# A change to a kernel

A Trainium2 kernel in raw Bass. Each change is traced through the code before it is run; then its result is given, and at the end why.

## The inputs

From the reference program:

~~~python
D_MODEL = 1024
BATCH = 1
SEQ = 512
DEPTH = 2
CHUNK = 64
N_MIXERS = 2
N_RWKV = (DEPTH + 1) // 2
N_MLSTM = DEPTH // 2
EPS = 1e-6
NEG = -1e30
RW_HEAD = 64
RW_HEADS = D_MODEL // RW_HEAD
LORA_W = 64
LORA_A = 64
LORA_G = 160
RW_SEGS = (D_MODEL, LORA_W, D_MODEL, D_MODEL, LORA_A, LORA_G)
RW_IN = sum(RW_SEGS)
GN_EPS = 64e-5
ML_HEADS = 8
ML_QK = D_MODEL // 2 // ML_HEADS
ML_V = D_MODEL // ML_HEADS
ML_QKW = 2 * ML_HEADS * ML_QK
ML_VW = ML_HEADS * ML_V
ML_IN = ML_QKW + 2 * ML_VW + 2 * ML_HEADS
CONV_W = 4
GATE_CAP = 15.0
D_FF = -(-(8 * D_MODEL) // (3 * 256)) * 256
N_RET_LAYERS = (DEPTH + 1) // 2
N_MLA_LAYERS = DEPTH // 2
ROPE_BASE = 10000.0
NORM_EPS = 1e-6
RET_HEADS = 4
RET_QK_DIM = D_MODEL // RET_HEADS
RET_V_DIM = 2 * RET_QK_DIM
RET_WIDTH = RET_HEADS * RET_V_DIM
RET_CHUNK = 128
MLA_HEADS = 16
MLA_NOPE = 128
MLA_ROPE = 64
MLA_V = 128
Q_LORA = 3 * D_MODEL // 4
KV_LORA = D_MODEL // 4
MLA_WIDTH = MLA_HEADS * MLA_V
Q_BLOCK = 128
PLE_DIM = 256
def setup_inputs(seed=0):
    out = dict(first_inputs(seed))
    for name, value in second_inputs(seed + 1).items():
        if name != "x":
            out[name + "_2"] = value
    return out
def setup_inputs(seed=0):
    import zlib
    import numpy as np
    out = dict(_drawn_inputs(seed))
    spreads = {}
    factors = {'rw_w2': 8.0,
     'rw_a0': 7.294,
     'rw_k_k': 6.302,
     'rw_k_a': 4.843,
     'rw_gn_w': 5.672,
     'rw_gn_b': 7.45,
     'ml_conv_b': 8.0,
     'ml_b_i': 23.401,
     'ml_hn_w': 4.421,
     'post_norm_g_2': 2.753,
     'ret_gn_g_2': 3.352,
     'mla_q_norm_g_2': 5.86,
     'mla_kv_norm_g_2': 3.603}
    for name, (base, spread) in spreads.items():
        noise = np.random.default_rng([zlib.crc32(name.encode()), seed]).standard_normal(out[name].shape)
        drawn = base * np.exp(spread * noise) if base else spread * noise
        out[name] = __import__('jax').numpy.asarray(drawn.astype(out[name].dtype))
    for name, factor in factors.items():
        out[name] = (out[name] * factor).astype(out[name].dtype)
    return out
~~~

## The kernel

This version passes the check below. Parts that the changes do not touch are left out, as marked.

~~~python
from contextlib import ExitStack
import numpy as np
import concourse.bass as bass
from concourse import mybir
F32 = mybir.dt.float32
F32R = mybir.dt.float32r
I32 = mybir.dt.int32
ALU = mybir.AluOpType
ACT = mybir.ActivationFunctionType
AX_X = mybir.AxisListType.X
P = 128
T = 512
D = 1024
KD = D // P
# ... lines 15 to 18 left out
SLOT = 2048
# ... lines 20 to 41 left out
        self.sem, self.n = sem, 0
# ... lines 43 to 60 left out
class Chip:
    def __init__(self, nc, ctx, io):
        self.nc, self.ctx, self.io = nc, ctx, io
# ... lines 64 to 74 left out
        self.ring = self.keep("ring", [P, SLOTS, SLOT])
# ... lines 76 to 133 left out
    def load(self, sp, b):
# ... lines 135 to 137 left out
        sp.dma_start(self.ring[:, s, :], self.io["stream"][b]).then_inc(self.w_full[s], 16)
# ... lines 139 to 157 left out
    def pe_features(self, pe, b0, u0, n, kt, rhs, before=None, split=None):
# ... lines 159 to 195 left out
    def pe_tokens(self, pe, b0, u0, n, kt, lhs, before=None, split=None):
# ... lines 197 to 228 left out
    def pe_long(self, pe, b0, u0, tiles, halves, kt, rhs, before=None, split=None):
        per = 2 * halves
# ... lines 231 to 265 left out
    def __init__(self, chip, b0, n, offset=None):
# ... lines 267 to 285 left out
    def wait(self, pe, b, i=0):
        pe.wait_ge(self.rest.sem, self.rest.of(self.place(b)) + 4 * i)
# ... lines 288 to 291 left out
    def __init__(self, chip, src, dst, tiles, gain, shift=None, bank=4, rstd=None, squares=None,
                 high=None, low=None, rooted=False):
# ... lines 294 to 345 left out
        sem = self.scaled[0] if self.shift or self.high else self.normed[0]
# ... lines 347 to 364 left out
    def wait(self, eng, k):
        eng.wait_ge(self.normed[0], self.normed[1] + k + 1)
class Step:
    def __init__(self, chip, name, results, tally=None):
        tally = tally or chip.step_tally()
        self.name, self.sem, self.base = name, tally.sem, tally.take(results)
# ... lines 371 to 375 left out
        self.sem = tally.sem
# ... lines 377 to 381 left out
        chip.entries[chip.phase] = self
# ... lines 383 to 392 left out
        chip.tail = self
# ... lines 394 to 453 left out
        chip.entries[chip.phase] = self
    def parts(self, k):
        return self.high(k), self.low(k)
    def wait(self, pe, k):
        pe.wait_ge(self.rest.sem, self.rest.of(k))
class RawTail:
# ... lines 460 to 466 left out
        chip.tail = self
# ... lines 468 to 470 left out
        nxt, S = self.next(), len(self.scales)
# ... lines 472 to 479 left out
        nxt, S = self.next(), len(self.scales)
# ... lines 481 to 491 left out
    def sums(self, pe, first):
        S = len(self.scales)
        for i in range(S):
            pe.wait_ge(self.added.sem, self.added.of(S * (KD - 3) + i))
            pe.matmul(self.c.bank[first + i][:, :], self.c.ones[:, :], self.acc[:, i, :], start=True, stop=False)
            pe.wait_ge(self.squared.sem, self.squared.of(S * (KD - 1) + i))
            pe.matmul(self.c.bank[first + i][:, :], self.c.ones[:, :], self.sq[:, i, (KD - 1) % 2, :],
# ... lines 499 to 514 left out
def ada_finish(chip, dve, first, last, biased, one_plus):
    dve.tensor_tensor(chip.mod[:, first:last], chip.mod[:, first:last], chip.v("ada_b")[:, first:last], ALU.add)\
       .then_inc(biased.sem, 1)
    dve.wait_ge(biased.sem, biased.of(0))
    for n in range(KD, 96, 24):
        if first <= n < last:
# ... lines 521 to 537 left out
        chip.floor = chip.top
# ... lines 539 to 550 left out
def rwkv_project(chip):
    chip.limit = SBUF
# ... lines 553 to 574 left out
    order = {s: n for n, s in enumerate("rkwavg")}
# ... lines 576 to 604 left out
    def tensor(pe):
# ... lines 606 to 632 left out
        def first(k, n):
            return three(pe, chip.pair(u_r + n // 2)[n % 2][:, :], parts[n // 2], k, slice(n % 2 * P, (n % 2 + 1) * P),
                         moving("r")(k), k == 0, k == KD - 1)
        for k in range(KD - 2):
            ready("r")(k)
            for n in range(4):
# ... lines 639 to 641 left out
                first(k, n)
            if k == 2:
                shift_block(3)
        for n in range(4):
            for k in range(KD - 2, KD):
                if n == 0:
                    ready("r")(k)
                mm = first(k, n)
# ... lines 650 to 923 left out
    def sync(sp, phase):
        x = chip.io["x"].rearrange("(k p) t -> p k t", p=P)
        sp.dma_start(chip.c_row[:, :], chip.io["c"].to_broadcast([P, D])).then_inc(c_in.sem, 16)
        sp.dma_start(chip.vec[:, :], chip.io["vec"]).then_inc(vec_in.sem, 16)
        for n in range(2):
            sp.dma_start(w_first[:, n, :], chip.io["first"][n]).then_inc(w_in[n].sem, 16)
        for n in range(2):
            sp.dma_start(chip.x[:, 4 * n:4 * n + 4, :], x[:, 4 * n:4 * n + 4, :]).then_inc(x_in[n].sem, 16)
        for i in range(4):
            chip.load(sp, b_sh + i)
            sp.dma_start(scales[i // 2][:, i % 2, :], chip.io["first"][2 + i]).then_inc(scale_in[i].sem, 16)
        sp.dma_start(chip.const[:, :], chip.io["const"]).then_inc(const_in.sem, 16)
# ... lines 936 to 940 left out
    def __init__(self, chip, name, per, pairs=KD):
        self.per = per
        self.step = Step(chip, "ch_" + name, per * pairs)
        self.sem = self.step.sem
    def wait(self, eng, p, k=None):
        eng.wait_ge(self.sem, self.step.of(p * self.per + (self.per - 1 if k is None else k)))
def rwkv_chunks(chip):
# ... lines 948 to 952 left out
    chip.top = chip.x_offset
# ... lines 954 to 956 left out
    chip.top = low_top
    SC.append(chip.keep("scores_1", [P, 2, NC_, 3 * CHUNK]))
    UV = [chip.keep(f"u_v_{n}", [P, NC_, 2, CHUNK]) for n in range(2)]
    ada_slot = chip.over("ada_slot", [P, SLOT], F32, chip.ring_offset)
# ... lines 961 to 974 left out
    def per(name, n, pairs=KD):
# ... lines 976 to 1001 left out
    g1_in, g1_sum = per("g1_in", 16, 2), per("g1_sum", 1, 4)
    ada_in, ada_sum = per("ada_in", 16), per("ada_sum", 2)
# ... lines 1004 to 1016 left out
    def tensor(pe):
# ... lines 1018 to 1026 left out
        def both(first, second, mm_of, steps):
            for n in range(4):
                for h in range(2):
                    for par in range(2):
                        mm = mm_of(first if par == 0 else second, par, h, 2 * n + par)
# ... lines 1032 to 1050 left out
        def outer(p, part):
            h = part
            first, second = 4 + 2 * part, 5 + 2 * part
            for n in range(4):
                for par in range(2):
                    s = system(h, 2 * n + par)
                    mm = pe.matmul(chip.bank[first + par][rows(par), n * P:(n + 1) * P]
# ... lines 1058 to 1103 left out
        def gate_tile(n, first):
            out = chip.bank[first + 1][:, :]
# ... lines 1106 to 1108 left out
            spread_heads(chip, pe, chip.bank[first][:, :], n, f.bsum).then_inc(spread_mm.sem, 1)
# ... lines 1110 to 1213 left out
    def scalar(act):
# ... lines 1215 to 1224 left out
        def gate_tile(n, first):
            gate_mm.wait(act, n)
            wu_mm.wait(act, n)
            act.activation(f.cum[:, n, :], chip.bank[first + 1][:, :], ACT.Copy, scale=chip.v("gn_w")[:, n:n + 1])\
# ... lines 1229 to 1310 left out
    def vector(dve):
# ... lines 1312 to 1340 left out
            else:
                dve.wait_ge(diagonal.sem, diagonal.of(0))
            for j in range(1, 8):
                k = 2 * (j - 1)
                if j > 1:
                    solved.wait(dve, p, k - 1)
                dve.tensor_tensor(product8[:, :, 0:j, 0:j], y_blocks[:, :, 0:j, 0:j],
                                  low_blocks[:, :, 0:j, j].unsqueeze(2).to_broadcast([64, 2, j, j]), ALU.mult)\
                   .then_inc(solved.sem, 1)
                solved.wait(dve, p, k)
                dve.tensor_reduce(y_blocks[:, :, 0:j, j], product8[:, :, 0:j, 0:j], AX_X, ALU.add)\
                   .then_inc(solved.sem, 1)
        def solve_corner(p):
            solved.wait(dve, p, 13)
            dve.tensor_tensor(product, low_all[:, 0:8, 8:16].unsqueeze(2).to_broadcast([64, 8, 8, 8]),
                              y_all[:, 8:16, 8:16].rearrange("p k j -> p j k").unsqueeze(1)
                              .to_broadcast([64, 8, 8, 8]), ALU.mult).then_inc(solved.sem, 1)
            solved.wait(dve, p, 14)
            dve.tensor_reduce(half[:, :, :], product, AX_X, ALU.add).then_inc(solved.sem, 1)
            solved.wait(dve, p, 15)
            dve.tensor_tensor(product, y_all[:, 0:8, 0:8].unsqueeze(2).to_broadcast([64, 8, 8, 8]),
                              half[:, :, :].rearrange("p k j -> p j k").unsqueeze(1).to_broadcast([64, 8, 8, 8]),
                              ALU.mult).then_inc(solved.sem, 1)
            solved.wait(dve, p, 16)
            dve.tensor_reduce(y_all[:, 0:8, 8:16], product, AX_X, ALU.add).then_inc(solved.sem, 1)
            solved.wait(dve, p, 17)
            dve.tensor_copy(square(sub[:, 0, :]), y_all.rearrange("p m j -> p j m")).then_inc(solved.sem, 1)
        def next_ada(n):
            ada_in.wait(dve, n)
            for j in range(2):
                ada_tile(chip, dve, ada_slot[:, j * D:(j + 1) * D], 3 * KD + 2 * n + j).then_inc(ada_sum.sem, 1)
        def merge(q, mm, out, dst, old, first):
            for par in range(2):
                mm.wait(dve, q, par)
                dve.tensor_tensor(dst[rows(par), :, :], bank(first + par, CHUNK)[rows(par), :, :], old[rows(par), :, :],
                                  ALU.add).then_inc(out.sem, 1)
        def mask(n):
            if n >= 3:
                gr_mm.wait(dve, n - 3)
                no_mm.wait(dve, n - 3)
            for part in range(2):
                for h in range(2):
                    s_mm.wait(dve, n, 2 * part + h)
                    dve.tensor_tensor(SC[n % 3][:, h, 4 * part:4 * part + 4, CHUNK:3 * CHUNK],
                                      bank(4 + 2 * part + h, P),
                                      chip.k("causal").unsqueeze(1).to_broadcast([P, 4, P]), ALU.mult)\
                       .then_inc(masked.sem, 1)
        def bonus_tile(n, first):
            spread_mm.wait(dve, n)
            av_mm.wait(dve, n)
            dve.tensor_tensor(f.v[:, n, :], chip.bank[first][:, :], f.v[:, n, :], ALU.mult).then_inc(bonus.sem, 1)
        def gated_tile(n, first):
            gate_out.wait(dve, n)
            biased.wait(dve, n)
            dve.tensor_tensor(f.v[:, n, :], chip.bank[first + 1][:, :], f.v[:, n, :], ALU.mult).then_inc(gated.sem, 1)
        def g1_row(n):
            g1_in.wait(dve, n // 2)
            ada_tile(chip, dve, g1_slot[:, n % 2, :], 2 * KD + n).then_inc(g1_sum.sem, 1)
        for p in range(-1, KD + 2):
            n, q, o = p + 1, p - 1, p - 2
            A, B, C = n < KD, 0 <= q < KD, 0 <= o
            solves = 0 <= p < KD
            if solves:
                solve_blocks(p)
            if C:
                y1_out.wait(dve, o)
                merge(o, y2_mm, y2_out, Y1, Y1, 2)
            if p == KD:
                bonus_tile(0, 0)
                g1_row(0)
                gated_tile(0, 0)
            if p == KD + 1:
                gated_tile(2, 0)
            if solves:
                solve_corner(p)
            if A:
                key(n)
                mask(n)
            if C:
                for par in range(2):
# ... lines 1421 to 1428 stand in the diff
            if B:
                X = XY[q % 2]
                if q:
                    t2_mm.wait(dve, q - 1)
                merge(q, x1_mm, x1_out, X1, X[:, 0, :, :], 0)
                if q:
                    wu_mm.wait(dve, q - 1)
                merge(q, y1_mm, y1_out, Y1, X[:, 1, :, :], 2)
            if p == KD:
                gated_tile(1, 4)
# ... lines 1439 to 1444 stand in the diff
            return buf[:, half_pairs * g:half_pairs * (g + 1), :]
        bonus_tile(3, 4)
        kept.wait(dve, KD - 1)
        n_out.wait(dve, KD - 1)
        wu_mm.wait(dve, KD - 1)
        for g in range(2):
            dve.tensor_tensor(part(X1, g), f.k[:, half_pairs * g:half_pairs * (g + 1), chunk(0)], decay_of(g, 0),
                              ALU.mult).then_inc(state.sem, 1)
        for c in range(1, NC_ - 1):
            new = (X1, Y1)[c % 2]
            for g in range(2):
                u = 2 * c + g
                base.wait(dve, u - 2)
                gs_mm.wait(dve, u - 2)
                dve.tensor_tensor(part(Tm, g), bank(g, CHUNK)[:, 0:half_pairs, :], part(Tm, g), ALU.add)\
                   .then_inc(grew.sem, 1)
                grew.wait(dve, u - 2)
# ... lines 1462 to 1467 stand in the diff
                bonus_tile(3 + c, 4 + 2 * (c % 2))
                gated_tile(3 + c, 4 + 2 * (c % 2))
        ada_sum.wait(dve, KD - 1)
        ada_finish(chip, dve, 3 * KD, 5 * KD, ada_biased, ada_one_plus)
    def gpsimd(pool):
        for p in range(KD):
            masked.wait(pool, p)
            if p >= 2:
                t1_mm.wait(pool, p - 2)
            for n, dst in enumerate((Lm[p % 2], systems(f.kb, p))):
                for par in range(2):
                    pool.tensor_tensor(dst[rows(par), :, :], scores_of(p, par)[:, :, 2 * CHUNK:3 * CHUNK],
                                       chip.k("levels")[rows(par), n * CHUNK:(n + 1) * CHUNK].unsqueeze(1)
                                       .to_broadcast([64, NS, CHUNK]), ALU.mult).then_inc(level.sem, 1)
                    level.wait(pool, p, 2 * n + par)
        o_out.wait(pool, KD - 1)
        r_add.wait(pool, KD - 1)
        for g in range(2):
            pool.tensor_copy(f.r[:, half_pairs * g:half_pairs * (g + 1), chunk(0)],
                             f.nkk[:, half_pairs * g:half_pairs * (g + 1), chunk(0)]).then_inc(summed.sem, 1)
        y2_mm.wait(pool, KD - 1)
        for c in range(1, NC_):
            for g in range(2):
                u = 2 * c + g
                here = slice(half_pairs * g, half_pairs * (g + 1))
                if c < NC_ - 1:
                    state.wait(pool, u - 2)
                    pool.tensor_tensor(Tm[:, here, :], (X1, Y1)[(c - 1) % 2][:, here, :], f.k[:, here, chunk(c)],
                                       ALU.add).then_inc(base.sem, 1)
                if c > 1:
                    collect(pool, u - 2)
        for g in range(2):
            collect(pool, 2 * (NC_ - 1) + g)
    def collect(pool, u):
        c, g = u // 2, u % 2
        os_out.wait(pool, u - 2)
        r = f.r[:, half_pairs * g:half_pairs * (g + 1), chunk(c)]
        pool.tensor_tensor(r, r, f.nkk[:, half_pairs * g:half_pairs * (g + 1), chunk(c)], ALU.add)\
            .then_inc(summed.sem, 1)
    def sync(sp, phase):
        sp.wait_ge(chip.phase_done, 4 * phase)
        sp.wait_ge(cleared.sem, cleared.of(2))
        wide = xy_dram.rearrange("a x s r t -> (a x s r t)").rearrange("(p n) -> p n", p=P)
        zero = XY[0][:, :, :, :].rearrange("p x s n -> p (x s n)")
        for n in range(2):
            sp.dma_start(wide[:, n * 520:(n + 1) * 520], zero[:, 0:520]).then_inc(zeros_out.sem, 16)
        def turn(p):
            masked.wait(sp, p)
            if p:
                rows_in.wait(sp, p - 1)
            for par in range(2):
                sp.dma_start(lt_dram[par, :, 0:CHUNK, :].rearrange("s r t -> r s t"),
                             scores_of(p, par)[:, :, 2 * CHUNK:3 * CHUNK]).then_inc(rows_out.sem, 16)
            rows_out.wait(sp, p)
            if p:
                solved.wait(sp, p - 1)
# ... lines 1524 to 1532 stand in the diff
            if p:
                inv_in.wait(sp, p - 1)
            else:
                sp.wait_ge(zeros_out.sem, zeros_out.of(31))
            for par in range(2):
                for n in range(2):
                    sp.dma_start(xy_dram[par, n].rearrange("s r t -> (s r t)").rearrange("(b x) -> b x", x=1040)[:, 0:1024]
                                 .rearrange("b (i t) -> b i t", t=CHUNK)[:, :, 0:16],
                                 sub[32 * par:32 * par + 32, n, 0:256].rearrange("s (i j) -> s i j", j=16))\
                      .then_inc(inv_out.sem, 16)
            inv_out.wait(sp, p)
            if p >= 2:
                y1_out.wait(sp, p - 2)
                x1_out.wait(sp, p - 2)
            for par in range(2):
                sp.dma_start(XY[p % 2][rows(par), :, :, :].rearrange("p x s n -> p (x s) n"),
                             xy_dram[par, :, :, 0:CHUNK, :].rearrange("x s r t -> r (x s) t")).then_inc(inv_in.sem, 16)
            if p + 1 < KD:
                turn(p + 1)
# ... lines 1552 to 1564 stand in the diff
    chip.limit = SBUF - 8 * SLOT
    f = chip.rwkv
    sq = chip.keep("sq", [P, 4, T])
    rows = chip.keep("gn_rows", [P, T])
    b_o, u_o = chip.take_blocks(4), chip.take_groups(4)
    z, scaled = f.k, f.v
    z_high = chip.over("z_high", [P, KD, T], F32R, f.nkk_offset)
    z_low = chip.over("z_low", [P, KD, T], F32R, f.v_offset)
    split, split_last = Split(chip, b_o, 2), Split(chip, b_o + 2, 2, offset=f.r_offset)
    tail = Tail(chip, f.kb_offset, u_o)
    x_back, g1_in = Load(chip), Load(chip)
    g1 = chip.keep("g1_weights", [P, KD // 2, D])
    g1_sum = Step(chip, "rw_g1_sum", KD // 2)
    ada_biased, ada_one_plus = Step(chip, "ada_biased", 1), Step(chip, "ada_one_plus", 0)
    mean_mm, centred, sq_done = Step(chip, "rw_mean", KD), Step(chip, "rw_centred", KD), Step(chip, "rw_sq", KD)
    var_mm, root, inverse = Step(chip, "rw_var", KD), Step(chip, "rw_root", 1), Step(chip, "rw_inverse", 1)
    with_gate_dve, with_gate_pool = Step(chip, "rw_with_gate_dve", 4), Step(chip, "rw_with_gate_pool", 4)
    spread, unit, gated = Step(chip, "rw_spread", KD), Step(chip, "rw_unit", KD), Step(chip, "rw_gated", KD)
    z_rounded, z_rest = Step(chip, "rw_z_rounded", KD), Step(chip, "rw_z_rest", KD)
    spread_bank = (4, 5, 7, 6)
    def tensor(pe):
        for n in range(KD + 2):
            if n < KD:
                if n >= 2:
                    pe.wait_ge(centred.sem, centred.of(n - 2))
                pe.matmul(chip.bank[4 + n % 2][:, :], chip.k("block_ones"), f.r[:, n, :], start=True, stop=True)\
                  .then_inc(mean_mm.sem, 1)
            if n >= 2:
                pe.wait_ge(sq_done.sem, sq_done.of(n - 2))
                sum_heads(chip, pe, chip.bank[6], n - 2, sq[:, (n - 2) % 4, :]).then_inc(var_mm.sem, 1)
        pe.wait_ge(centred.sem, centred.of(KD - 1))
        pe.wait_ge(inverse.sem, inverse.of(0))
        for n in range(KD):
            if n >= 4:
                pe.wait_ge(unit.sem, unit.of(n - 4))
            spread_heads(chip, pe, chip.bank[spread_bank[n % 4]][:, :], n, rows).then_inc(spread.sem, 1)
        for s in range(2):
            split.wait(pe, b_o + s)
            chip.wait_pair(pe, u_o + s)
        parts = [split.parts(b_o + s, KD, 2 * P) for s in range(2)]
        for k in range(KD):
            pe.wait_ge(z_rest.sem, z_rest.of(k))
            for m in range(4):
                mm = three(pe, chip.pair(u_o + m // 2)[m % 2][:, :], parts[m // 2], k, slice(m % 2 * P, (m % 2 + 1) * P),
                           (z_high[:, k, :], z_low[:, k, :]), k == 0, k == KD - 1)
                if k == KD - 1:
                    mm.then_inc(chip.gemm_done, 1)
        chip.pe_features(pe, b_o + 2, u_o + 2, 2, KD, lambda k: (z_high[:, k, :], z_low[:, k, :]), split=split_last)
        tail.tensor(pe)
    def scalar(act):
        act.dma_start(g1[:, :, :], chip.io["gains"][0, 0, 1]).then_inc(g1_in.sem, 16)
        act.dma_start(chip.x[:, :, :], chip.io["x"].rearrange("(k p) t -> p k t", p=P)).then_inc(x_back.sem, 16)
        split.high(act, b_o)
        for n in range(KD):
            act.wait_ge(centred.sem, centred.of(n))
            if n >= 4:
                act.wait_ge(var_mm.sem, var_mm.of(n - 4))
            act.activation(sq[:, n % 4, :], f.r[:, n, :], ACT.Square).then_inc(sq_done.sem, 1)
        act.wait_ge(var_mm.sem, var_mm.of(KD - 1))
        act.activation(rows[:, :], chip.bank[6][:, :], ACT.Sqrt, bias=chip.gn_eps[:, :], scale=1.0 / HEAD)\
           .then_inc(root.sem, 1)
        split.high(act, b_o + 1)
        for n in range(KD):
            act.wait_ge(gated.sem, gated.of(n))
            act.activation(z_high[:, n, :], z[:, n, :], ACT.Copy).then_inc(z_rounded.sem, 1)
            if n == 3:
                act.wait_ge(with_gate_dve.sem, with_gate_dve.of(3))
                act.wait_ge(with_gate_pool.sem, with_gate_pool.of(3))
                split_last.high(act, b_o + 2)
        split_last.high(act, b_o + 3)
        for n in range(4):
            tail.square(act, n)
        tail.next().split.high(act, tail.next().b0)
        for n in range(4, KD - 1):
            tail.square(act, n)
        tail.scalar(act)
    def gpsimd(pool):
        split.low(pool, b_o)
        for n in range(4, KD):
            pool.wait_ge(sq_done.sem, sq_done.of(n))
# ... lines 1645 to 1653 left out
    def vector(dve):
# ... lines 1655 to 1677 left out
        for n in range(KD // 2):
            ada_tile(chip, dve, g1[:, n, :], 2 * KD + KD // 2 + n).then_inc(g1_sum.sem, 1)
        dve.wait_ge(g1_sum.sem, g1_sum.of(KD // 2 - 1))
# ... lines 1681 to 1684 left out
    chip.floor = chip.base_floor
# ... lines 1686 to 1696 left out
def ffn(chip, layer):
# ... lines 1698 to 1724 left out
    if ada_next:
        ada_slot = chip.keep("ada_slot", [P, D])
        ada_sum = Step(chip, "ada_sum", 40)
# ... lines 1728 to 1740 left out
    def scalar(act):
# ... lines 1742 to 1750 left out
        for n in range(2):
            act.dma_start(gain_w[:, 4 * n:4 * n + 4, :], chip.io["gains"][layer, 1, n]).then_inc(gain_in[n].sem, 16)
# ... lines 1753 to 1760 left out
    def vector(dve):
# ... lines 1762 to 1770 left out
        def next_ada(t):
            dve.wait_ge(ada_here, 16 * (t + 1))
            ada_tile(chip, dve, ada_slot[:, :], 48 + t).then_inc(ada_sum.sem, 1)
        if ada_next:
            for n in range(KF):
                up(n // 4, n % 4)
                if n < 20:
                    next_ada(2 * n)
                    next_ada(2 * n + 1)
            dve.wait_ge(ada_sum.sem, ada_sum.of(39))
# ... lines 1781 to 1800 left out
    def sync(sp, phase):
        for n in range(KF + 2 * KD):
# ... lines 1803 to 1805 left out
            for t in (2 * n - 6, 2 * n - 5) if 3 <= n < 23 else ():
                if t:
                    sp.wait_ge(ada_sum.sem, ada_sum.of(t - 1))
                sp.dma_start(ada_slot[:, :], chip.io["ada_next"][t]).then_inc(ada_here, 16)
# ... lines 1810 to 1817 left out
def mlstm(chip):
# ... lines 1819 to 1881 left out
    def tensor(pe):
# ... lines 1883 to 1950 left out
        def out_tile(n, first, last):
            b = b_w + n // 2
            for k in range(first, last):
# ... lines 1954 to 2253 left out
class Rope:
    def __init__(self, chip, column):
        self.chip, self.column = chip, column
# ... lines 2257 to 2263 left out
    def load(self, act):
        act.dma_start(self.pos[:, :], self.chip.io["pos"].to_broadcast([P, T])).then_inc(self.pos_ready.sem, 16)
# ... lines 2266 to 2291 left out
    def wait(self, eng):
        eng.wait_ge(self.ready.sem, self.ready.of(0))
# ... lines 2294 to 2296 left out
        chip.post, self.chip, self.phase = self, chip, chip.phase
    def next(self):
        return self.chip.entries[self.phase + 1]
def retention(chip):
# ... lines 2301 to 2322 left out
    before = chip.tail
# ... lines 2324 to 2407 left out
    def scalar(act):
        rope.load(act)
        act.dma_start(fall[:, :, :], chip.io["ret_decay"].rearrange("p (h t) -> p h t", h=RH))\
# ... lines 2411 to 2552 left out
class PleEntry:
# ... lines 2554 to 2569 left out
        chip.entries[chip.phase] = self
        split.prefetched = split.swapped = True
    def tensor(self, pe):
        chip = self.c
# ... lines 2574 to 2592 left out
    def scalar(self, act):
        chip, a = self.c, self.a
        act.dma_start(self.p_in[:, :, :], chip.io["p"][self.layer].rearrange("(k p) t -> p k t", p=P))\
# ... lines 2596 to 2658 left out
    def wait(self, pe, k):
        pe.wait_ge(self.rest.sem, self.rest.of(k))
# ... lines 2661 to 2665 left out
    chip.top = chip.base_floor + 4 * 6 * KD * T
# ... lines 2667 to 2676 left out
        tail, chip.out_ready = None, added
# ... lines 2678 to 2743 left out
    before = chip.tail
# ... lines 2745 to 2781 left out
        chip.pe_features(pe, b_r, u_r, 1, KD, h_parts, split=split)
        chip.pe_features(pe, b_g, u_g, 4, KD, h_parts, split=split)
# ... lines 2784 to 3042 left out
def block_trunk(nc, io, phases):
    with ExitStack() as ctx:
        chip = Chip(nc, ctx, io)
# ... lines 3046 to 3048 left out
        for phase in phases:
            chip.begin_phase()
            first = chip.blocks
            program = phase(chip)
            programs.append(program[:4])
            syncs.append((range(first, chip.blocks), program[4] if len(program) > 4 else None))
        n_blocks = chip.blocks
        assert n_blocks == io["stream"].shape[0], (n_blocks, io["stream"].shape)
# ... lines 3057 to 3063 left out
        def _(sp):
# ... lines 3065 to 3070 left out
            for k in range(KD):
                sp.wait_ge(chip.out_ready.sem, chip.out_ready.of(k))
                sp.dma_start(io["y"][k * P:(k + 1) * P, :], chip.x[:, k, :]).then_inc(out_done, 16)
# ... lines 3074 to 3200 left out
    s, t, same = p % 64, q % 64, p // 64 == q // 64
# ... lines 3202 to 3221 left out
def ada_blocks(i, first, last):
    return [ada_tiles(i, 0).reshape(24, 2, P, D).transpose(0, 2, 1, 3).reshape(24, P, 2 * D)[first:last]]
# ... lines 3224 to 3234 left out
def kernel(**inputs):
# ... lines 3236 to 3238 left out
    arrays = {
# ... lines 3240 to 3242 left out
        "first": first_blocks(i),
# ... lines 3244 to 3252 left out
    io = {name: nc.dram_tensor(f"in_{name}", a.shape, mybir.dt.from_np(a.dtype), kind="ExternalInput").ap()
          for name, a in arrays.items()}
    io["y"] = nc.dram_tensor("out_y", (D, T), F32, kind="ExternalOutput").ap()
    block_trunk(nc, io, [phase for phase, _ in stages()])
    r = run_bass_kernel_spmd(nc, [{f"in_{name}": a for name, a in arrays.items()}], core_ids=[0])
    return np.ascontiguousarray(r.results[0]["out_y"].T)[None]
~~~

## The check

Each version is built for the chip and then run in the instruction-level simulator with its race detector on. The run must end, and the outputs must be finite and agree with the reference within bounds. A version can fail by a data race, a semaphore race, a deadlock, NaN or inf, wrong values, a read of memory that it has not written, or a refusal by the build. The simulator fills memory that was never written with NaN and refuses most reads of bytes that still belong to an earlier tile.

## Change 1, to the kernel above

~~~diff
--- before.py
+++ after.py
@@ -1421,8 +1421,6 @@
                     g_out.wait(dve, o, par)
                     r = systems(f.r, o)[:, par:NC_:2, :]
                     dve.tensor_tensor(r, bank(2 + par, P)[:, :, CHUNK:P], r, ALU.add).then_inc(r_add.sem, 1)
-            if solves:
-                next_ada(p)
             if p == KD:
                 bonus_tile(1, 4)
                 g1_row(1)
@@ -1439,6 +1437,10 @@
                 bonus_tile(2, 0)
                 g1_row(2)
                 g1_row(3)
+                next_ada(0)
+            if p == KD + 1:
+                next_ada(1)
+                next_ada(2)
         def decay_of(g, c):
             return ends[:, half_pairs * g:half_pairs * (g + 1), c:c + 1].to_broadcast([P, half_pairs, CHUNK])
         def part(buf, g):
@@ -1462,6 +1464,8 @@
                 if c > 1:
                     os_mm.wait(dve, u - 4)
                 dve.tensor_tensor(part(new, g), part(Tm, g), decay_of(g, c), ALU.mult).then_inc(state.sem, 1)
+            if c <= 5:
+                next_ada(2 + c)
             if c == 1:
                 gated_tile(3, 4)
             if c <= 4:
@@ -1524,9 +1528,6 @@
             sp.dma_start(low_t[:, 0:256].rearrange("s (i j) -> s i j", j=16),
                          lt_dram.rearrange("a s r t -> (a s r t)").rearrange("(b x) -> b x", x=1040)[:, 0:1024]
                          .rearrange("b (i t) -> b i t", t=CHUNK)[:, :, 0:16]).then_inc(rows_in.sem, 16)
-            if p:
-                ada_sum.wait(sp, p - 1)
-            sp.dma_start(ada_slot[:, :], chip.io["first"][6 + p]).then_inc(ada_in.sem, 16)
         turn(0)
         for p in range(KD):
             solved.wait(sp, p)
@@ -1552,13 +1553,17 @@
         gr_mm.wait(sp, KD - 3)
         no_mm.wait(sp, KD - 3)
         chip.load(sp, b_g)
-        ada_sum.wait(sp, KD - 1)
         for n in range(2):
             if n:
                 g1_sum.wait(sp, 1)
             sp.dma_start(g1_slot[:, :, :], chip.io["gains"][0, 0, 0, :, 2 * n:2 * n + 2, :]).then_inc(g1_in.sem, 16)
+        g1_sum.wait(sp, 3)
+        for n in range(KD):
+            if n:
+                ada_sum.wait(sp, n - 1)
+            sp.dma_start(ada_slot[:, :], chip.io["first"][6 + n]).then_inc(ada_in.sem, 16)
         y1_out.wait(sp, KD - 1)
-        g1_sum.wait(sp, 3)
+        ada_sum.wait(sp, KD - 1)
     diagonal = Step(chip, "ch_diagonal", 1)
     return tensor, scalar, vector, gpsimd, sync
 def rwkv_output(chip):
~~~

### Trace

1. Hunks in order.
   - (a) The vector loop loses `if solves: next_ada(p)`, which stood once per trip p = 0..7.
   - (b) The p == KD block gains `next_ada(0)` after `g1_row(3)`. A new p == KD + 1 block gains `next_ada(1)` and `next_ada(2)`.
   - (c) The state loop gains `next_ada(2 + c)` for c <= 5.
   - (d) `turn(p)` on sync loses `ada_sum.wait(sp, p - 1)` and the load of `first[6 + p]` into `ada_slot`.
   - (e) The end of sync loses `ada_sum.wait(sp, KD - 1)` before the `g1_slot` loads. It gains a loop of eight `ada_slot` loads after `g1_sum.wait(sp, 3)`, and closes on `y1_out` and `ada_sum.wait(sp, KD - 1)`.
   - Touched: `ada_slot` (over the ring at `chip.ring_offset`, 8 KiB per partition), `g1_slot`, columns of `chip.mod`, and the semaphores `ada_in`, `ada_sum`, `g1_in`, `g1_sum`. No new buffer and no PSUM bank.

2. Count of calls. KD = 1024/128 = 8 and T/CHUNK = 512/64 = 8 chunks. `range(-1, KD + 2)` is -1..9, so p = 8 runs `next_ada(0)` and p = 9 runs 1 and 2. The state loop `range(1, NC_ - 1)` is c = 1..6; c = 1 gives 3, c = 3 gives 5, c = 5 gives 7, and c = 6 gives none. Every n of 0..7 occurs once, in rising order. The loads run `range(KD)` with index `6 + n`, so 6..13 as before. Columns are `3 * KD + 2 * n + j`: 24, 25 for n = 0, and 38, 39 for n = 7. That matches `ada_finish(chip, dve, 3 * KD, 5 * KD, ...)`, which follows `ada_sum.wait(dve, KD - 1)` and covers 24..39.

3. Semaphore values of the new loop. `per("ada_in", 16)` makes wait n the value base + 16(n + 1); `per("ada_sum", 2)` makes wait n base + 2(n + 1).
   - n = 0: load 0 raises `ada_in` to 16, DVE passes its wait for 16, and two tiles raise `ada_sum` to 2.
   - n = 1: sync waits for 2, then loads, and `ada_in` goes to 32.
   - n = 7: sync waits for 14, loads, DVE waits for 128 and brings `ada_sum` to 16; the closing sync wait asks for 16.
   
   Could two loads fill one another's count? The Trainium skill's DMA page warns that two DMAs in flight on one semaphore mix their counts. Here load n + 1 is issued only after `ada_sum` of n, which DVE raises only after `ada_in` reached its full count. One load is in flight at a time.

4. Overwrite of `ada_slot` while read: load n + 1 waits for both tiles of n, and each tile carries its increment. Ordered.

5. Do `g1_slot` and `ada_slot` share bytes? The placement of `g1_slot` is in left-out lines; the removed wait suggests that they do. Suppose they do. Sync now loads g1 half 0, waits `g1_sum` 1, loads half 1, waits `g1_sum` 3, then loads `ada_slot`. `g1_row(2)` and `g1_row(3)` raise `g1_sum` to 4 results, which is exactly what `wait(3)` asks. So ada never lands on unread g1 data, and no ada load precedes g1, so the removed wait has nothing left to guard between them.

6. Did the removed `ada_sum.wait(sp, KD - 1)` guard something else for g1? It proved DVE was past the C part of trip 7. Sync is already past `solved.wait(sp, 7)`, which is in the same trip's `solve_corner`. The stretch between them holds `r_add` merges of o = 5 into `f.r`, read from PSUM. `f.r` is a kept tensor that lives on, so it is not under `g1_slot`.

7. Waits that left `turn(p)`. `ada_sum.wait(sp, p - 1)` stood after the `rows_in` load in `turn`, so it never guarded `low_t` or `lt_dram`; those have `solved.wait(sp, p - 1)`, `rows_in.wait(sp, p - 1)` and `masked.wait(sp, p)`. The next action in the loop is `solved.wait(sp, p)`, raised by DVE in trip p, later than the tiles of trip p - 1 on a FIFO queue. The `XY[p % 2]` load has its own `y1_out.wait(sp, p - 2)` and `x1_out.wait(sp, p - 2)`, which DVE raises after the old tile position of trip p - 1. Everything the removed wait proved is proved again.

8. Waits that left DVE. `ada_in.wait(dve, p)` came after `solve_corner(p)`. Did it protect `sub` from the copy of trip p + 1 while `inv_out` of p reads it? No: load p was issued in `turn(p)`, before `inv_out` of p. What protects it is `inv_out.wait(sp, p)` ahead of `turn(p + 1)`, whose `rows_in` load feeds `solve_blocks(p + 1)`. The `rows_in` wait on DVE lies in left-out lines, but the diff does not touch it.

9. Same for the mask of n = p + 3 over `SC[p % 3]`, still being read by the `rows_out` DMA of p. Sync's `rows_out.wait(sp, p)` precedes the `rows_in` load of p, needed by `solve_blocks(p)`, three trips' work earlier. It does not hang on ada.

10. Cycle search. DVE at p = 8 does B first: `y1_out` of q = 7 is raised before `g1_row(2)`. Sync needs, up to ada load 0: `gr_mm`/`no_mm` of 5, `g1_sum` 1 (rows 0 and 1, each ahead of row 2), `g1_sum` 3 (ahead of `next_ada(0)`). DVE never waits for a sync action that itself waits on a later DVE action. In the state loop, c = 1 runs `next_ada(3)` after `state.of(u)` increments; PE and Pool wait on `state`, ACT on `os_mm`, and none of them on ada. Sync's remaining duty is nothing but ada loads, since `chip.load(sp, b_g)` came earlier. The last load needs `ada_sum` of 6, raised at c = 4. No loop closes.

11. Late life of `ada_slot`. Does `b_g` land on it? In the passing order `load(sp, b_g)` was issued before `ada_sum.wait(sp, KD - 1)`, while `ada_slot` could still be read, and that version ran clean under the race detector; the load's own slot choice is unprinted, but unchanged. Ring loads of `rwkv_output` follow this sync function, which now ends on `ada_sum` 7, with `g1_sum` 3 and `y1_out` 7 also waited for. So no stream block overwrites an unread ada tile. The first ada load is later than before, so the earlier ring content is no nearer.

12. Operands: `ada_tile` is called with the same slot slices and the same engine; `c_row` is still read by `g1` tiles in `rwkv_output`, so it is alive in the state loop. A scratch inside `ada_tile`, if any, is unprinted; `g1_row` already calls it in trip 8.

13. Weighing. The riskiest new access is the load of `ada_slot` after g1 over possibly the same ring bytes; `g1_sum.wait(sp, 3)` closes it, and `ada_sum.wait(sp, KD - 1)` closes its far end. Counts, order and final values agree. The residual doubt is an unseen alias of `ada_slot` with a late buffer. The forecast is a pass.

Verdict before the run: it passes the check (chance of passing: 88 in 100).

### Result

The version passed the check. It also gave the right result on a Trainium2 chip.

## Why change 1 passed

A near version failed with a data race:

~~~text
RaceCondition: Single-core race (core 0)
WRITE(g1_weights_59_107) without proper synchronization with prior op WRITE(ada_slot_41_89) that updates step55 to 16, but this WRITE only waited on step55 >= 0. Both are SDMA packets (numbered per (queue, engine) ring, over the whole run, in the order their producers registered them): prior is packets on HWDGE queue of SP (qSPDynamicHW) engines 0,1,2,3,4,5,6,7,8,9,10,11,12,13,14,15 (#103 on engine 0); current is packets on HWDGE queue of SP (qSPDynamicHW) engines 0,1,2,3,4,5,6,7,8,9,10,11,12,13,14,15 (#104 on engine 0): same ring (engine 0), but no packet from #103 up to (not including) #104  [cut]
[cut]
~~~

From that version to this one:

~~~diff
--- before.py
+++ after.py
@@ -1554,14 +1554,15 @@
         no_mm.wait(sp, KD - 3)
         chip.load(sp, b_g)
-        sp.dma_start(ada_slot[:, :], chip.io["first"][6]).then_inc(ada_in.sem, 16)
         for n in range(2):
             if n:
                 g1_sum.wait(sp, 1)
             sp.dma_start(g1_slot[:, :, :], chip.io["gains"][0, 0, 0, :, 2 * n:2 * n + 2, :]).then_inc(g1_in.sem, 16)
-        for n in range(1, KD):
-            ada_sum.wait(sp, n - 1)
+        g1_sum.wait(sp, 3)
+        for n in range(KD):
+            if n:
+                ada_sum.wait(sp, n - 1)
             sp.dma_start(ada_slot[:, :], chip.io["first"][6 + n]).then_inc(ada_in.sem, 16)
         y1_out.wait(sp, KD - 1)
-        g1_sum.wait(sp, 3)
+        ada_sum.wait(sp, KD - 1)
     diagonal = Step(chip, "ch_diagonal", 1)
     return tensor, scalar, vector, gpsimd, sync
~~~

The easiest place to break is the pair `ada_slot` and `g1_slot`, both loaded by SP. The message of the near version shows that the bytes overlap; the placement of `g1_slot` is not printed.

The near version issued `sp.dma_start(ada_slot[:, :], chip.io["first"][6])` just ahead of the `g1_slot` loop. Its first trip has no wait, so `g1_weights_59_107` "only waited on step55 >= 0" while `ada_slot_41_89` raises step55 to 16. The pair #103 and #104 on one ring is likely that load and the first `g1_slot` load. The buffer `g1` of `rwkv_output`, also named `g1_weights`, is loaded through `act`, not SP.

The rule comes from the Trainium skill's DMA page, and the message agrees: a DMA's write is not ordered after an earlier DMA's write by their shared queue; a wait that proves the earlier DMA's full completion count orders the two writes.

This version loads `g1_slot` first. `g1_sum.wait(sp, 3)` then holds every `ada_slot` load until DVE, behind `g1_in`, has used all four rows. Later loads wait on `ada_sum.wait(sp, n - 1)`. In the kernel before the change, `ada_sum.wait(sp, KD - 1)` ahead of the `g1_slot` loop gave the opposite order the same protection.

The trace in hindsight. Step 5 decided it: it supposed shared bytes and closed them with `g1_sum.wait(sp, 3)`. The near version's message confirms the overlap.

Step 9 is false in "three trips' work earlier": `mask(n)` runs in trip n - 1, so n = p + 3 runs in trip p + 2, two trips after `solve_blocks(p)`. The ordering it argued still holds.

Left-out lines or guesses: the DVE wait on `rows_in` (step 8), the contents of `SC` behind `scores_of` (step 9), the slot of `b_g` and the order of later ring loads (step 11), and the use of `c_row` in `ada_tile` (step 12). The result settles for this run that `b_g` and the late `ada_slot` loads do not clash.

To carry over. When DMA loads into overlapping buffers are reordered on one queue, check that the later load waits on a semaphore proving the earlier load landed and was consumed; queue order alone does not give this.
